# A change to a kernel

A Trainium2 kernel in raw Bass. Each change is traced through the code before it is run; then its result is given, and at the end why.

## The inputs

From the reference program:

~~~python
D_MODEL = 1024
BATCH = 1
SEQ = 512
DEPTH = 1
GRID_W = 64
CTX_LEN = 256
EPS = 1e-6
N_MOD = 6
SSD_EXPAND = 2
D_SSD = SSD_EXPAND * D_MODEL
SSD_HEADDIM = 64
SSD_HEADS = D_SSD // SSD_HEADDIM
SSD_GROUPS = 4
SSD_HPG = SSD_HEADS // SSD_GROUPS
SSD_STATE = 128
SSD_CONV = 3
SSD_CHUNK = 128
D_BC = SSD_GROUPS * SSD_STATE
D_XBC = D_SSD + 2 * D_BC
DT_MIN = 1e-3
DT_MAX = 1e-1
ATT_HEADS = 16
ATT_KV_HEADS = 4
ATT_GROUP = ATT_HEADS // ATT_KV_HEADS
ATT_HEADDIM = 64
WINDOW = 128
ATT_BLOCK = 128
D_Q = ATT_HEADS * ATT_HEADDIM
D_KV = ATT_KV_HEADS * ATT_HEADDIM
ROPE_BASE = 10000.0
D_FF = 2816
FFN_CONV = 3
N_BRANCH = 2
Z0 = 0
XBC0 = Z0 + D_SSD
DT0 = XBC0 + D_XBC
Q0 = DT0 + 2 * SSD_HEADS
K0 = Q0 + D_Q
V0 = K0 + D_KV
G0 = V0 + D_KV
D_IN = G0 + N_BRANCH * D_MODEL
CHUNK = 64
MEM_LEN = 256
NEG = -1e30
FOX_HEAD_DIM = 64
D_FOX = 3 * D_MODEL // 4
FOX_HEADS = D_FOX // FOX_HEAD_DIM
Q_BLOCK = 128
D_S5 = 3 * D_MODEL // 4
S5_GROUP = 16
S5_GROUPS = D_S5 // S5_GROUP
def setup_inputs(seed=0):
    out = dict(first_inputs(seed))
    for name, value in second_inputs(seed + 1).items():
        if name != "x":
            out[name + "_2"] = value
    return out
def setup_inputs(seed=0):
    import zlib
    import numpy as np
    out = dict(_drawn_inputs(seed))
    spreads = {}
    factors = {'ctx': 3.76,
     'b_mod': 5.101,
     'norm1_g': 4.253,
     'norm2_g': 3.496,
     'ssd_conv_b': 8.0,
     'ssd_d': 51.156,
     'ssd_norm_g': 6.457,
     'att_sink': 8.0,
     'ffn_conv_b': 8.0,
     'g_norm_2': 8.0,
     'g_mem_norm_2': 8.0,
     'g_final_2': 8.349,
     'b_merge_2': 41.701,
     'lam_re_2': 64.0,
     'lam_im_2': 64.0,
     'log_step_2': 62.712,
     's5_b_re_2': 64.0,
     's5_b_im_2': 64.0,
     's5_c_re_2': 64.0,
     's5_c_im_2': 64.0,
     'b_glu_2': 64.0}
    for name, (base, spread) in spreads.items():
        noise = np.random.default_rng([zlib.crc32(name.encode()), seed]).standard_normal(out[name].shape)
        drawn = base * np.exp(spread * noise) if base else spread * noise
        out[name] = __import__('jax').numpy.asarray(drawn.astype(out[name].dtype))
    for name, factor in factors.items():
        out[name] = (out[name] * factor).astype(out[name].dtype)
    return out
~~~

## The kernel

This version passes the check below. Parts that the changes do not touch are left out, as marked.

~~~python
from contextlib import ExitStack
import numpy as np
import concourse.bass as bass
from concourse import mybir
ALU = mybir.AluOpType
ACT = mybir.ActivationFunctionType
F32 = mybir.dt.float32
F32R = mybir.dt.float32r
BF16 = mybir.dt.bfloat16
AXX = mybir.AxisListType.X
P = 128
EPS = 1e-6
# ... lines 13 to 18 left out
VECS = [("bmod", 48), ("g1", 8), ("g2", 8), ("cw0", 24), ("cw1", 24), ("cw2", 24), ("cb", 24),
        ("sg", 16), ("fw0", 44), ("fw1", 44), ("fw2", 44), ("fb", 44), ("fg", 8), ("gn", 8),
        ("gm", 8), ("gf", 8), ("bmerge", 24), ("bglu", 6), ("lre", 24), ("lim", 24),
# ... lines 22 to 63 left out
        before, self.users[k] = self.users[k], use
# ... lines 65 to 87 left out
SHARE = {"dt": 2.4, "x1": 1.92, "state0": 6.34, "xbc0": 5.18, "xbc1": 13.1, "taps0": 0.36, "taps1": 0.01,
# ... lines 89 to 91 left out
         "q": 8.33, "qrot": 3.05, "gate": 15.43, "kst": 0.84, "fl": 8.62, "forget": 8.0, "fq": 3.12, "gf": 5.5,
         "qm": 5.45, "fv": 2.7, "fscore": 0.45, "fpt": 0.25, "fpv": 5.66, "mscore": 5.0, "gm": 6.05, "mpt": 1.56,
         "mpv": 2.33, "s5bar": 2.58, "s5pow": 1.5, "s5x": 8.48, "s5scan": 1.25, "s5tab": 5.23, "s5g": 4.62,
         "s5out": 6.33, "s5gelu": 2.6, "s5q": 5.92, "s5k": 1.02, "s5u": 0.94, "s5rot": 3.12, "s5back": 0.59,
# ... lines 96 to 131 left out
def tm_steps(name, nb, chunks, cost=3.0):
    out, tail = [], []
    for q in nb:
        for c in range(chunks):
            out.append((cost, tail + [("tm", name, q, c)]))
            tail = [("tmout", name, q, c)]
# ... lines 138 to 157 left out
def window_steps():
# ... lines 159 to 161 left out
    def scores(i):
        return [(SHARE["score"], [("score", i, j)]) for j in range(4)] + [(0.0, [("scored", i)])]
# ... lines 164 to 166 left out
    for i in range(16):
        t, n = apply(i), scores(i + 1) if i < 15 else []
        out += n[:1] + (apply(i - 1)[-1:] if i else []) + alternate(t[:-1], n[1:])
    return scores(0), out + apply(15)[-1:]
def q_steps(m):
    return [(SHARE["q"], [("q", m), ("qout", m)]), (SHARE["qrot"], [("qrot", m)])]
def gate_steps(i):
    return [(SHARE["gate"], [("gate", i), ("gateout", i)])]
def beside_window():
    out = []
    for kv in range(3):
        out += ([(SHARE["qrot"], [("qrot", 9)])] if kv == 1 else []) + [(SHARE["kst"], [("kst", kv + 1)])]
        a, b = q_steps(2 * kv + 2), q_steps(2 * kv + 3)
        out += a[:1] + b[:1] + a[1:] + gate_steps(2 * kv + 4) + b[1:] + (gate_steps(2 * kv + 5) if kv < 2 else [])
    out.insert(2, (0.0, [("root", "y")]))
    out.insert(6, (0.0, [("rms", "y")]))
    return out + sum((gate_steps(i) for i in range(9, 15)), [])
def powers_ops():
    ops = [("a", "first", 0)] + [("a", x, k) for k in (1, 2, 4) for x in ("re", "im")] + [("a", "turn", 0)]
    ops += [("z8", "phase", i) for i in range(3)]
    for tab in ("z8", "q8"):
        ops.append((tab, "first", 0))
        for k in (1, 2, 4):
# ... lines 190 to 227 stand in the diff
    o += [("mpt", 1, 0)] + s5(5, "g") + [("mscore", 2, 1)] + s5(4, "out") + [("mscored", 2), ("mscore", 3, 0), ("mpt", 1, 1)] + s5(4, "gelu")
    o += [("gm", 2), ("mpv", 1)] + s5(4, "tanh", "y") + s5(5, "q") + [("gmout", 2), ("mpt", 2, 0), ("mscore", 3, 1), ("mpt", 2, 1)]
    o += [("mscored", 3)] + s5(5, "x", "rot") + [("gm", 3)] + s5(5, "k") + [("mpv", 2)] + s5(5, "scan", "back", "hp") + [("mpt", 3, 0)]
    return o + [("gf", 5), ("gmout", 3), ("mpt", 3, 1)] + s5(5, "gelu") + [("gfout", 5), ("mpv", 3)] + s5(5, "tanh", "y") + [("yin",)] + s5(5, "out")
def states_and_z(g):
    out = merge(ssd_states(g), z_steps(g - 1))
    m = 4 * g - 2
    late = [("zgate", m), ("zsum", m - 1), ("zgate", m + 1)]
    for x in late:
        out.remove(x)
    i = out.index(("state", g, 0, 4)) + 1
    return out[:i] + late + out[i:]
AHEAD_OF = [
    (('mpair', 0), ('ypair5', 5)), (('fpair', 4), ('gs', 3)), (('fpair', 1), ('gs', 2)), (('mpair', 1), ('fpair', 1)),
    (('tmout', 'w_mv', 1, 0), ('H', 7)), (('mv', 1, 1), ('H', 1)), (('total', 'x2'), ('mv', 0, 1)),
    (('mv', 0, 0), ('root', 'x2')), (('mkout', 0), ('duo', ('up', 0), ('up', 22), 7)), (('h2', 0), ('mk', 2)),
    (('piece', 24), ('mod', 10, 1)), (('mod', 9, 3), ('os', 6)), (('rms', 'mem'), ('modt', 7)),
    (('root', 'mem'), ('modsel', 5)), (('memsq', 7), ('os', 1)), (('memsq', 6), ('piece', 6)),
    (('reload',), ('qpair', 3)), (('score', 12, 2), ('pt', 11, 1)), (('score', 11, 1), ('pt', 10, 0)),
    (('pt', 9, 3), ('gate', 9)), (('qrot', 6), ('pv', 7)), (('score', 8, 3), ('pt', 7, 2)),
    (('pt', 7, 1), ('score', 8, 1)), (('kst', 3), ('pt', 7, 0)), (('q', 6), ('scored', 7)),
    (('pt', 6, 0), ('pt', 6, 2)), (('gate', 7), ('qrot', 5)), (('pt', 5, 3), ('score', 6, 3)),
    (('pt', 5, 1), ('pt', 5, 3)), (('pt', 4, 0), ('score', 5, 2)), (('q', 5), ('pv', 3)), (('pt', 3, 3), ('q', 5)),
# ... lines 251 to 256 left out
    (('gateout', 2), ('qrot', 1)), (('qrot', 0), ('gateout', 0)), (('out', 3, 1), ('tmout', 'w_v', 0, 2)),
# ... lines 258 to 304 left out
def steps():
    mod = lambda j: [("mod", j, n) for n in range(4)]
    turned = lambda j: [("modsel", j), ("modout", j)]
    two = lambda name, j: [(name, 2 * j), (name, 2 * j + 1)]
    o = [("init",), ("norm1",), ("bring",)] + mod(0)[:2] + [("total", "in"), ("root", "in")] + mod(0)[2:] + [("modt", 0)]
    o += turned(0) + [("rms", "in")] + two("hv", 0) + two("h1", 0) + mod(1) + [("modt", 1)] + turned(1) + [("dtx", 0)]
    o += two("hv", 1) + two("h1", 1) + [("dtx", 1)] + mod(2) + [("modt", 2)] + turned(2) + [("dtx", 2)]
    o += two("hv", 2) + two("h1", 2) + [("by root", 6), ("dtx", 3)] + mod(3) + [("modt", 3)] + turned(3)
    o += [("dtx", 4), ("hv", 6), ("hv", 7), ("dtx", 5)] + two("h1", 3) + [("dtx", 6), ("dtx", 7)]
# ... lines 314 to 319 left out
    o += merge(ssd_states(3), z_steps(2)) + merge(ssd_chunks(3), kv_steps())
    z = [s for _, t in z_steps(3) for s in t]
    o += z[:-3] + [("rope",)] + z[-3:]
    o += [("a2",), ("q", 0), ("ysum",), ("q", 1), ("fence", "ssd"), ("qout", 0), ("qrot", 8), ("kst", 0)]
    o += [("qout", 1), ("gate", 0), ("gateout", 0), ("qrot", 0), ("gate", 1), ("gateout", 1), ("qrot", 1), ("gate", 2), ("gateout", 2)]
    first, rest = window_steps()
    o += [s for _, t in first for s in t] + [("gate", 3), ("gateout", 3)] + merge(rest, beside_window())
    o += [("fence", "att"), ("gate", 15)] + [("qpair", k) for k in range(8)] + [("gateout", 15), ("reload",)]
    ahead, behind = weighted_mods()
    for m in range(8):
        o += ahead["oa", m] + [("oa", m), ("ypair", 2 * m), ("ypair", 2 * m + 1)] + behind["oa", m]
    mem = [[("memsq", k) for k in range(8)], [("total", "mem")], [("rms", "mem")]] + [[("memh", k), ("memh", k + 1)] for k in range(0, 8, 2)]
    o += [("memload",)]
    for m in range(8):
        o += ahead["os", m] + [("os", m)] + behind["os", m] + {0: mem[0], 2: mem[1], 3: [("root", "mem")], 4: mem[2], 5: mem[3] + mem[4], 6: mem[5] + mem[6]}.get(m, [])
    for m in range(8):
        o += ahead["wout", m] + [("sums", "x1", m - 1)] * (m > 0) + [("wout", m)] + behind["wout", m]
    o += [("memout",), ("fence", "mix"), ("root", "x1"), ("mk", 0), ("total", "x1"), ("mk", 1), ("rms", "x1"), ("mk", 2), ("h2", 0), ("mk", 3), ("h2", 1)]
    o += sum(([("h2", k)] * (k > 1) + [("duo", ("up", 0), ("up", 22), k)] for k in range(8)), []) + [("mkout", m) for m in range(4)]
    for m in range(22):
        o += [("up", m), ("up", 22 + m), ("act", m)]
    o += sum(([("sums", "x2", m - 1)] * (m > 0) + [("down", m)] + [("memin",)] * (m == 1) + [("s5num",)] * (m == 3) for m in range(8)), [])
    o += [("sums", "x2", 7), ("root", "x2"), ("mv", 0, 0), ("mv", 0, 1), ("total", "x2"), ("memback",), ("tmout", "w_mv", 0, 0), ("tmout", "w_mv", 0, 1)]
    o += [("mv", 1, 0), ("rms", "x2"), ("H", 0), ("H", 1), ("H", 2), ("mv", 1, 1)]
# ... lines 344 to 350 stand in the diff
    for m in range(2, 6):
        o += [("gs", m)] + parts[m - 2] if m < 4 else []
    o += parts[2] + [("gs", 4)] + parts[3] + [("gs", 5)]
    for m in range(6):
        o += [("glu", m)] + [("spair", m - 1)] * (m > 0)
    o += [("spair", 5)] + gates_of_branches()
    o += [("o2", 0), ("join", 6), ("join", 7), ("o2", 1), ("o2", 2), ("o2", 3), ("xback",)] + [("o2", k) for k in range(4, 8)]
    o += [("tile", 0), ("tile", 1), ("o2t", 2), ("tile", 2), ("o2t", 3), ("tile", 3)]
    return o
def gates_of_branches():
    o = []
    built = {(0, 0): (0, 1), (0, 1): (2, 3)}
    for j in range(4):
        for q in range(3):
            if (q, j) in SEVEN:
                i = max(t for t, s in enumerate(o) if s[0] == "proj")
                o[i:i] = [("weight sum", q, j, 0)] + [("quarter", 4)] * ((q, j) == (2, 0))
                o += [("weight sum", q, j, 1)]
                for i in range(4):
                    o += [("seven", q, j, i)] + [("join", 2 * j + i - 3)] * (q == 0 and i in (1, 2))
                o += [("proj", q, 2 * j), ("proj", q, 2 * j + 1)]
                continue
            for m in (2 * j, 2 * j + 1):
                made = [("quarter", n) for n in built.get((q, m), ())]
# ... lines 375 to 382 left out
def gemm_of(s):
# ... lines 384 to 398 left out
    one = {"z": ("w_z", 8, "hT"), "gate": ("w_g", 8, "hT"), "oa": ("w_oa", 8, "qp"), "os": ("w_os", 16, "yp"),
           "wout": ("w_out", 8, "mp"), "up": ("w_up", 8, "h2"), "down": ("w_down", 22, "pr"), "u": ("w_u", 8, "H"),
           "fq": ("w_fqk", 8, "H"), "gf": ("w_gf", 8, "H"), "qm": ("w_qm", 8, "H"), "gm": ("w_gm", 8, "H"),
           "gs": ("w_gs", 8, "H"), "glu": ("w_glu", 6, "yg5")}.get(k)
    return (one[0], s[1], one[1], one[2], LAT) if one else None
def blocks_of(s):
# ... lines 405 to 414 left out
    if s[0] == "fl":
# ... lines 416 to 419 left out
    if s[0] == "tm" and s[3] == 0:
# ... lines 421 to 426 left out
class Plan:
    def __init__(self):
# ... lines 429 to 446 left out
        for t, s in enumerate(self.order):
            mine = blocks_of(s)
            if mine:
                done += sum(b[2] for b in mine)
                more = done + AHEAD - (s[0] in ("tm", "duo"))
# ... lines 452 to 473 left out
def program(nc, A, out, plan, before):
    ctx = ExitStack()
    with ctx:
# ... lines 477 to 510 left out
        def sbuf(name, shape, kb, dt=F32):
            return nc.alloc_sbuf_tensor_at(name, shape, dt, offset=384 + int(kb * 1024))
# ... lines 513 to 602 left out
        ym = sbuf("ym", [P, 4, L], 114)
        fhead = [sbuf(f"fhead{i}", [P, 2, L], 114 + 8 * i) for i in (0, 1)]
        vf = sbuf("vf", [P, 4, 768], 134)
        Pf = sbuf("Pf", [P, 2, 1280], 146)
        ffs = sbuf("ffs", [12, 4, L], 146)
        PTf = sbuf("PTf", [P, 1280], 156)
        PTg = [sbuf("PTg", [P, 896], 130), sbuf("PTh", [P, 384], 50)]
        smf = sbuf("smf", [P, 8, 4], 161)
        frows = sbuf("frows", [P, L], 162, F32R)
        fold, pickf = sbuf("fold", [P, 32], 155), sbuf("pickf", [P, 32], 161.375, F32R)
        eyes, fmask = sbuf("eyes", [P, 192], 133.5, BF16), sbuf("fmask", [P, 192], 161.5, BF16)
        uT = sbuf("uT", [P, 2, L], 50)
        Kt, bpad = sbuf("Kt", [P, 2, 128], 110), sbuf("bpad", [P, 2, 4, 2, 16], 111)
        y8 = [sbuf("y8a", [P, L], 112), sbuf("y8b", [P, L], 221.25)]
        apow, arev = sbuf("apow", [P, 2, 24, 9], 164), sbuf("arev", [P, 2, 24, 8], 165.75)
        cc, bbar = sbuf("cc", [P, 2, 24, 16], 167.25), sbuf("bbar", [P, 2, 24, 16], 170.25)
        z8, q8 = sbuf("z8", [P, 2, 24, 8], 173.5), sbuf("q8", [P, 2, 24, 8], 175)
        rot = sbuf("rot", [P, 2, 2, 256], 176.5)
        magm = sbuf("magm", [P, 2, 2, 4, 64], 180.5)
        u8 = sbuf("u8", [P, 3, L], 184.5)
        Qc = sbuf("Qc", [P, 2, 4, 9, 16], 190.5)
        ptmp = sbuf("ptmp", [P, 576], 195)
        BA, Gx = sbuf("BA", [P, 2, 4, 128], 197.25), sbuf("Gx", [P, 2, 4, 128], 201.25)
        Tp = sbuf("Tp", [P, 8, 128], 205.25)
# ... lines 627 to 633 stand in the diff
        smm = sbuf("smm", [P, 8, 4], 161.25)
        ysv = sbuf("ysv", [P, 6, L], 134)
        sg5 = sbuf("sg5", [P, 6, L], 174)
        yg5_h, yg5_l = sbuf("yg5_h", [P, 6, L], 122, F32R), sbuf("yg5_l", [P, 6, L], 162, F32R)
        ysp_h, ysp_l = sbuf("ysp_h", [P, 6, L], 90, F32R), sbuf("ysp_l", [P, 6, L], 102, F32R)
        Z5 = sbuf("Z5", [P, 2, L], 218)
        yf2_h, yf2_l = sbuf("yf2_h", [P, 6, L], 150, F32R), sbuf("yf2_l", [P, 6, L], 186, F32R)
        ym2_h, ym2_l = sbuf("ym2_h", [P, 4, L], 202, F32R), sbuf("ym2_l", [P, 4, L], 210, F32R)
        gt2 = sbuf("gt2", [P, 8, L], 170)
        in_time = lambda k: ysv[:, k, :].rearrange("p (t j) -> p j t", j=64)
        as_time = lambda x: x.rearrange("p (j t) -> p j t", t=8)
        quads = lambda x: x.rearrange("p (i j) -> p i j", j=64)
        X2 = sbuf("X2", [P, 4, 1024], 134)
        T_h = [sbuf(f"T{n}h", [P, 4, 256], kb, F32R)[:, :, :] for n, kb in enumerate((134, 142, 50))] + [H_h[:, 0:4, 256:512]]
        T_l = [sbuf(f"T{n}l", [P, 4, 256], kb, F32R)[:, :, :] for n, kb in enumerate((138, 146, 198))] + [H_l[:, 0:4, 256:512]]
        tq = sbuf("tq", [P, 3, 4, 256], 162)
        part = sbuf("part", [P, 4, 256], 218)
        xrow = sbuf("xrow", [P, 4, 512], 134)
        o2h, o2l = sbuf("o2h", [P, 5, 1024], 58, F32R), sbuf("o2l", [P, 5, 1024], 78, F32R)
        gains = sbuf("gains", [P, 1024], 198)
        squares = sbuf("squares", [P, 2, 512], 98)
        sum4 = small("sum4", [P, 4, 2])
        mp2_h = sbuf("mp2_h", [P, 8, L], 114, F32R)
# ... lines 657 to 702 left out
        def fscores(h, n):
            a = 128 if n == 1 else 0
            return ps[:, bank_of(("fscore", h, 0 if n == 1 else n)), a:a + (n + 1) * 128]
# ... lines 706 to 739 left out
        def fence(engine, name):
            told = {"PE": [turned, ssd_done, sums_done] if name == "ssd" else [], "ACT": [x_high, a_moved, a_func, a_step], "DVE": [v_xlow, v_moved, v_made, v_step], "POOL": [p_xlow, p_made, p_step]}
            table.points["at fence", name, engine.name] = sum((x.so_far() for x in told[engine.name]), []) or engine.here()
        def others(engine, name):
            for e in FOUR:
                engine.wait_ge(at("at fence", name, e.name))
        def tensor_program():
# ... lines 747 to 848 left out
            def token_major(s):
# ... lines 850 to 853 left out
                p = plan.first["tm", name, q, 0]
# ... lines 855 to 872 left out
            for s in plan.order:
# ... lines 874 to 897 left out
                elif k == "duo":
                    two, q = s[1:3], s[3]
                    hi, lo = PAIR[gemm_of(two[0])[3]]
                    for x in two:
# ... lines 902 to 905 left out
                    PE.wait_ge(at("pair", gemm_of(two[0])[3], q))
                    for x in two:
# ... lines 908 to 912 left out
                    for x in two:
# ... lines 914 to 967 left out
                elif k == "mv":
# ... lines 969 to 974 left out
                    for c in (0, 1):
                        use = ("tm", "w_mv", n, c)
# ... lines 977 to 983 left out
                    for c in (0, 1):
                        use = ("tm", "w_mv", n, c)
# ... lines 986 to 1125 left out
                elif k == "tm":
# ... lines 1127 to 1142 left out
                elif k == "fence":
                    if s[1] == "ssd":
                        fence(PE, "ssd")
                    elif s[1] == "att":
                        fence(PE, "att")
                        ring_of_gemms[0] = G7
                    elif s[1] == "mix":
                        fence(PE, "mix")
                    elif s[1] == "two":
                        fence(PE, "two")
                        ring_of_gemms[0] = G01
                    elif s[1] == "glu":
                        fence(PE, "glu")
# ... lines 1156 to 1159 left out
                elif k == "score":
# ... lines 1161 to 1179 left out
                    last.then_inc(*scores_done.mark(("scores", i, j)))
# ... lines 1181 to 1201 left out
                elif k == "s5g":
                    m = s[1]
                    for q in (0, 1):
                        b = bank((s, q), OLDEST)
                        PE.wait_ge(at("B powers", m, q))
# ... lines 1207 to 1209 left out
                elif k == "s5k":
# ... lines 1211 to 1213 left out
                    PE.wait_ge(at("C powers", m))
# ... lines 1215 to 1232 left out
                elif k == "s5out":
# ... lines 1234 to 1244 left out
                    last.then_inc(*s5_done.mark(("s5 out", m)))
                elif k == "fl":
                    narrow(s, 12, "H", LAT)
                elif k == "fscore":
# ... lines 1249 to 1252 left out
                    banks = [bank(("fscore", h, FGROUP[g][0]), OLDEST) for h in pair]
                    PE.wait_ge(at("fq", p))
                    PE.wait_ge(at("fq", 6 + p))
                    PE.wait_ge(at("forget rows"))
# ... lines 1257 to 1275 left out
                elif k == "fpv":
# ... lines 1277 to 1280 left out
                    for kb in range(4):
                        for h in (2 * m, 2 * m + 1):
                            PE.wait_ge(at("fPT", h, kb))
                            hp = (h % 2) * 64
                            last = e.matmul(ps[hp:hp + 64, b, kb * 128:L], vf[:, kb, h * 64:(h + 1) * 64], fcol(h, kb), start=(kb == 0), stop=(kb == 3))
                    last.then_inc(*mixed.mark(("fattended", m)))
                elif k == "mscore":
                    _, h, n = s
                    b = bank(s, OLDEST)
                    PE.wait_ge(at("qm", h))
                    PE.wait_ge(at("memory back"))
# ... lines 1292 to 1316 left out
        def scalar_program():
# ... lines 1318 to 1360 left out
            for t, s in enumerate(plan.order):
                k = s[0]
                split_high(plan.upto[t])
                if k == "init":
                    ACTE.wait_ge(at("vectors"))
                    e.activation(tmp16[:, :], V("c", 0, 16), ACT.Tanh, scale=0.5).then_inc(*a_func.mark(("tanh c",)))
# ... lines 1367 to 1430 left out
                elif k == "conv":
                    _, g, i = s
                    for t0, t1 in gemm_of(("xbc", g, i))[4]:
# ... lines 1434 to 1437 left out
                        e.activation(sq[:, j, 0:t1 - t0], dst, ACT.Tanh).then_inc(*a_func.mark(("tanh", "x") + key))
# ... lines 1439 to 1477 left out
                elif k == "zgate":
# ... lines 1479 to 1482 left out
                    e.activation(sq[:, i, :], ps[:, bank_of((src, 0)), :], ACT.Tanh, scale=0.5).then_inc(*a_func.mark(("tanh z", m)))
# ... lines 1484 to 1491 left out
                elif k == "tmout":
# ... lines 1493 to 1495 left out
                    ACTE.wait_ge(at("gemm", ("tm",) + s[1:]))
# ... lines 1497 to 1499 left out
                    e.copy(d[:, c, q * 256:(q + 1) * 256], ps[:, bank_of(("tm",) + s[1:]), 0:256]).then_inc(
                        *a_moved.mark(("out of", ("tm",) + s[1:]), ("token major", name, q, c)))
# ... lines 1502 to 1512 left out
                elif k == "fence":
                    fence(ACTE, s[1])
                    if s[1] == "two":
# ... lines 1516 to 1532 left out
                elif k == "qrot" and s[1] < 8:
                    m = s[1]
                    ACTE.wait_ge(at("rotated", m))
                    if m >= 4:
                        for j in range(4):
                            ACTE.wait_ge(at("scores", 4 * (m // 2 - 2) + 3, j))
# ... lines 1539 to 1556 left out
                elif k == "gateout":
                    i, src = s[1], ("gate", s[1])
                    ACTE.wait_ge(at("gemm", src, 0))
                    if i >= 6:
                        for j in range(4):
                            ACTE.wait_ge(at("scores", 3 if i < 9 else 7 if i < 12 else 11, j))
                    e.activation(gt[:, i, :], ps[:, bank_of((src, 0)), :], ACT.Tanh, scale=0.5).then_inc(*a_func.mark(("gate made", i), ("out of", (src, 0))))
                elif k == "reload":
                    ACTE.wait_ge(at("gemm", ("gate", 15), 0))
                    for i in range(4):
                        e.dma_start(yraw[:, 4 * i:4 * i + 4, :], A["ysc"][:, 4 * i:4 * i + 4, :]).then_inc(*y_back[i].mark(("y back", i)))
# ... lines 1568 to 1570 left out
                elif k == "ypair":
                    j = s[1]
                    high_part("yp", j, yraw[:, j, :], *at("y back", j // 4))
# ... lines 1574 to 1592 left out
                elif k == "act":
# ... lines 1594 to 1596 left out
                    e.activation(ub[:, i, :], ua[:, slot("ua", m), :], ACT.Tanh).then_inc(*a_func.mark(("tanh u", m)))
# ... lines 1598 to 1635 left out
                elif k == "fqout":
                    m, src = s[1], ("fq", s[1])
# ... lines 1638 to 1643 left out
                    e.mul(fboth(p, i), ps[:, b, :], 1.0 if i else 0.125).then_inc(*a_moved.mark(("out of", (src, 0)), ("fq", m)))
                elif k == "forget":
                    fu, fw, fn, fl = (ffs[:, i, :] for i in range(4))
                    softplus("forget", fl, fu, fw, fn)
# ... lines 1648 to 1655 left out
                elif k == "s5gelu":
                    m = s[1]
                    i = take(ACTE, sq_ring, ("gelu", m))
                    y = ps[:, bank_of(("s5out", m)), :]
                    ACTE.wait_ge(at("s5 out", m))
                    e.activation(sq[:, i, :], y, ACT.Square).then_inc(*a_func.mark(("y5 squared", m)))
                elif k == "s5tanh":
                    m = s[1]
                    i = slot("sq", ("gelu", m))
                    ACTE.wait_ge(at("gelu argument", m))
                    e.activation(sq[:, i, :], sq[:, i, :], ACT.Tanh, scale=0.7978845608028654).then_inc(*a_func.mark(("gelu tanh", m)))
                elif k == "fscore":
# ... lines 1668 to 1671 left out
                    for n in FGROUP[g]:
                        for h in (2 * p, 2 * p + 1):
                            drained = {0: (), 1: (("out of", ("fscore", h, 0)),)}.get(n, (("out of", ("fscore", h, n)),))
# ... lines 1675 to 1678 left out
                elif k == "fscored":
# ... lines 1680 to 1690 left out
                elif k == "fout":
                    j = s[1]
                    ACTE.wait_ge(at("fattended", j))
                    e.copy(yf[:, j, :], ps[:, bank_of(("fpv", j)), :]).then_inc(*a_moved.mark(("out of", ("fpv", j)), ("fox", j)))
                elif k in ("gfout", "gmout"):
                    m = s[1]
                    src = ("gf", m) if k == "gfout" else ("gm", m)
                    i = take(ACTE, sq_ring, src)
                    ACTE.wait_ge(at("gemm", src, 0))
                    e.activation(sq[:, i, :], ps[:, bank_of((src, 0)), :], ACT.Tanh, scale=0.5).then_inc(*a_func.mark(("tanh gate", src)))
                elif k == "qmout":
                    m, src = s[1], ("qm", s[1])
                    ACTE.wait_ge(at("gemm", src, 0))
                    e.mul(ym[:, m, :], ps[:, bank_of((src, 0)), :], float(128) ** -0.5).then_inc(*a_moved.mark(("out of", (src, 0)), ("qm", m)))
# ... lines 1705 to 1727 left out
                elif k == "gs":
# ... lines 1729 to 1731 left out
                    e.activation(sq[:, i, :], ps[:, bank_of((s, 0)), :], ACT.Tanh, scale=0.5).then_inc(*a_func.mark(("tanh gs", m)))
                elif k == "ypair5":
                    ACTE.wait_ge(at("y5 back"))
                    high_part("yg5", s[1], in_time(s[1]))
                elif k == "glu":
# ... lines 1737 to 1739 left out
                    e.activation(Z5[:, i, :], ps[:, bank_of((s, 0)), :], ACT.Tanh, scale=0.25, bias=V("bglu", m)).then_inc(
                        *a_func.mark(("tanh glu", m), ("out of", (s, 0))))
# ... lines 1742 to 1749 left out
                elif k == "gl":
# ... lines 1751 to 1756 left out
                    e.activation(gt2[:, i, :], ps[:, bank_of((s, 0)), :], ACT.Tanh, scale=0.5, bias=V("bmerge", q * 8 + m)).then_inc(
                        *a_func.mark(("tanh gl", q, m), ("out of", (s, 0))))
# ... lines 1759 to 1766 left out
                elif k == "seven":
# ... lines 1768 to 1777 left out
                    elif i == 3:
                        for h in (1, 0):
# ... lines 1780 to 1782 left out
                            e.activation(x, x, ACT.Tanh, scale=0.5, bias=V("bmerge", q * 8 + m)).then_inc(*a_func.mark(("tanh gl", q, m)))
# ... lines 1784 to 1816 left out
        def vector_program():
# ... lines 1818 to 1957 left out
            def cmul(q, o, a, z, n, tmp):
                zr = z[0].unsqueeze(2).to_broadcast([P, 24, n])
                zi = z[1].unsqueeze(2).to_broadcast([P, 24, n])
                tt(tmp, a[1 - q], zi, ALU.mult)
                tt(o[q], a[q], zr, ALU.mult)
                tt(o[q], o[q], tmp, ALU.add if q else ALU.subtract)
            def square_phase(*events):
                tt(K(14), K(13), K(13), ALU.mult)
                tt(K(15), K(12), K(12), ALU.mult)
                tt(K(15), K(15), K(14), ALU.subtract)
                after_last()
                e.scalar_tensor_tensor(out=K(16), in0=K(12), scalar=2.0, in1=K(13), op0=ALU.mult, op1=ALU.mult).then_inc(*v_step.mark())
                after_last()
                e.tensor_copy(K(12), K(15)).then_inc(*v_step.mark())
                after_last()
                e.tensor_copy(K(13), K(16)).then_inc(*v_step.mark(*events))
            def power_step(op, *events):
                name, kind, k = op
                part = lambda t, q, a, b: t[:, q, :, a:b]
                if name == "a" and kind == "first":
                    e.memset(apow[:, 0, :, 0], 1.0).then_inc(*v_step.mark())
                    e.memset(apow[:, 1, :, 0], 0.0).then_inc(*v_step.mark())
                    tt(apow[:, 0, :, 1], K(2), K(6), ALU.mult)
# ... lines 1981 to 1987 stand in the diff
                        e.tensor_copy(arev[:, :, :, t], apow[:, :, :, 7 - t]).then_inc(*v_made.mark(*[("factor powers",)] * (t == 7)))
                elif kind == "phase":
                    if k == 0:
                        for o, a in ((K(12), K(6)), (K(13), K(5))):
                            after_last()
                            e.tensor_copy(o, a).then_inc(*v_step.mark())
                    square_phase()
                else:
                    tab = z8 if name == "z8" else q8
                    if kind == "first":
                        e.memset(tab[:, 0, :, 0], 1.0).then_inc(*v_step.mark())
# ... lines 1999 to 2005 stand in the diff
                k = s[0]
                split_low(plan.upto[t])
                if k == "init":
                    DVE.wait_ge(at("vectors"))
                    e.memset(cs_[:, :], 0.0).then_inc(*v_made.mark())
                    DVE.wait_ge(at("tanh c"))
                    after_last()
                    e.scalar_tensor_tensor(out=cs_[:, 0:16], in0=tmp16[:, :], scalar=1.0, in1=V("c", 0, 16), op0=ALU.add, op1=ALU.mult).then_inc(
                        *v_made.mark())
                    after_last()
                    e.tensor_scalar(cs_[:, 0:16], cs_[:, 0:16], 0.5, None, ALU.mult).then_inc(*v_made.mark(("silu c",)))
                    for n, w in [(n, 24) for n in CW] + [(n, 22) for n in FW] + [("bmerge", 24), ("bglu", 6)]:
                        e.tensor_scalar(V(n, 0, w), V(n, 0, w), 0.5, None, ALU.mult).then_inc(
                            *v_made.mark(*[("vectors halved",)] * (n == "bglu")))
                    e.tensor_tensor(V("gn", 0, 8), V("gn", 0, 8), V("fg", 0, 8), ALU.mult).then_inc(*v_made.mark())
                    DVE.wait_ge(at("constants"))
                    e.tensor_copy(maskb[:, 0, :], ident).then_inc(*v_made.mark())
                    e.tensor_copy(maskb[:, 1:3, :].rearrange("p a b -> p (a b)"), cst[:, 512:768]).then_inc(*v_made.mark(("bf16 masks",)))
                    after_last()
                elif k == "norm1":
                    for j in range(1, 8):
                        DVE.wait_ge(at("square", "in", j - 1) + at("square", "in", j))
                        after_last()
                        e.tensor_tensor(acc1[:, :], acc1[:, :] if j > 1 else sq1[:, slot("sq1", ("in", 0)), :],
# ... lines 2030 to 2055 left out
                elif k == "modout":
# ... lines 2057 to 2059 left out
                    if j < 4:
                        b, two = bank_of(("mod", j)), slice(2 * j, 2 * j + 2)
# ... lines 2062 to 2067 left out
                        e.scalar_tensor_tensor(out=A1[:, two, :], in0=modS[:, 8 + 2 * j:10 + 2 * j, :], scalar=1.0,
# ... lines 2069 to 2159 left out
                elif k == "conv":
                    _, g, i = s
                    for t0, t1 in gemm_of(("xbc", g, i))[4]:
# ... lines 2163 to 2165 left out
                        DVE.wait_ge(at("tanh", "x", *key))
# ... lines 2167 to 2225 left out
                elif k == "zgate":
# ... lines 2227 to 2229 left out
                    silu_of(z, ps[:, bank_of((src, 0)), :], at("tanh z", m), ("out of", (src, 0)))
# ... lines 2231 to 2267 left out
                elif k == "fence":
                    fence(DVE, s[1])
                    if s[1] == "two":
                        DVE.wait_ge(at("x read"))
                        DVE.wait_ge(at("memory back"))
# ... lines 2273 to 2291 left out
                elif k == "score":
# ... lines 2293 to 2295 left out
                    row_max(S, scores_row(i, j)[1], at("scores", i, j), ("row max", i, j))
# ... lines 2297 to 2356 left out
                elif k == "act":
                    m = s[1]
                    x = ub[:, slot("ub", m), :]
                    DVE.wait_ge(at("tanh u", m))
# ... lines 2361 to 2441 left out
                elif s == ("s5bar", 0):
                    fre = K(10).unsqueeze(2).to_broadcast([P, 24, 16])
                    fim = K(11).unsqueeze(2).to_broadcast([P, 24, 16])
                    t = vtmp[:, 0:384].rearrange("p (a b) -> p a b", b=16)
                    b0 = bbar[:, 0, 0:24, :]
                    DVE.wait_ge(at("s5 in"))
# ... lines 2448 to 2450 left out
                elif k == "s5bar":
                    fre = K(10).unsqueeze(2).to_broadcast([P, 24, 16])
                    fim = K(11).unsqueeze(2).to_broadcast([P, 24, 16])
                    t = vtmp[:, 0:384].rearrange("p (a b) -> p a b", b=16)
# ... lines 2455 to 2461 left out
                elif k == "s5pow":
                    i = s[1]
                    power_step(powers_ops()[i], *[("phase powers",)] * (i == N_POW - 1))
                elif k == "s5q":
                    m = s[1]
                    if m:
                        DVE.wait_ge(at("s5 out", m - 1))
# ... lines 2469 to 2483 left out
                elif k == "s5rot":
                    m = s[1]
                    tre, tim = rot[:, m % 2, 0, :], rot[:, m % 2, 1, :]
                    x = ps[:, bank_of(("s5x", m)), :]
                    DVE.wait_ge(at("driven", m))
                    DVE.wait_ge(at("turns", m))
# ... lines 2490 to 2505 left out
                elif k == "s5back":
                    m = s[1]
                    tre, tim = rot[:, m % 2, 0, :], rot[:, m % 2, 1, :]
# ... lines 2509 to 2512 left out
                    e.tensor_tensor(half(W_(1), 1), half(W_(3), 0), tim, ALU.mult).then_inc(*v_step.mark(("turns read", m)))
                elif k == "s5hp":
                    m = s[1]
                    DVE.wait_ge(at("turns read", m))
                    if m:
                        DVE.wait_ge(at("s5 out", m - 1))
# ... lines 2519 to 2524 left out
                elif k == "s5gelu":
                    m = s[1]
                    y, q = ps[:, bank_of(("s5out", m)), :], sq[:, slot("sq", ("gelu", m)), :]
# ... lines 2528 to 2530 left out
                    e.tensor_tensor(q, q, y, ALU.mult).then_inc(*v_step.mark(("gelu argument", m)))
                elif k == "s5y":
                    m = s[1]
                    y, q = ps[:, bank_of(("s5out", m)), :], sq[:, slot("sq", ("gelu", m)), :]
                    DVE.wait_ge(at("gelu tanh", m))
                    if m >= 2:
                        DVE.wait_ge(at("y5 stored", m - 2))
                    e.scalar_tensor_tensor(out=y8[m % 2][:, :], in0=q, scalar=1.0, in1=y, op0=ALU.add, op1=ALU.mult).then_inc(
                        *v_moved.mark(("out of", ("s5out", m)), ("s5 y", m), ("free", "sq", ("gelu", m))))
                elif k == "fl":
                    DVE.wait_ge(at("gemm", s, 0))
                    e.tensor_scalar(ffs[:, 3, :], ps[0:12, bank_of((s, 0)), :], -1.0, V("bfc")[0:12, :], ALU.mult, ALU.subtract).then_inc(
                        *v_moved.mark(("out of", (s, 0)), ("forget logits",)))
                elif k == "forget":
                    fu, fw, fn, fl = (ffs[:, i, :] for i in range(4))
                    DVE.wait_ge(at("forget logits"))
                    softplus("forget", fl, fu, fw, fn)
                    after_last()
                    e.tensor_tensor_scan(fu, ones[0:12, 0:1].to_broadcast([12, L]), fl, 0.0, ALU.mult, ALU.add).then_inc(*v_step.mark())
                    e.tensor_tensor(fold[:, :], ident[:, 0:32], ident[:, 32:64], ALU.add).then_inc(*v_step.mark())
                    after_last()
                    DVE.wait_ge(at("forget rows clear"))
# ... lines 2553 to 2560 left out
                    for r in (slice(0, 64), slice(64, 128)):
                        e.tensor_copy(eyes[r, 64:128], ident[r, r]).then_inc(*v_step.mark())
                        e.tensor_copy(fmask[r, 0:128], maskb[0:64, 2, :]).then_inc(*v_step.mark())
                        e.tensor_copy(fmask[r, 128:192], maskb[64:128, 2, 64:128]).then_inc(
                            *v_made.mark(*[("forget rows",)] * (r.start == 64)))
                elif k == "fscore":
# ... lines 2567 to 2573 left out
                elif k == "fscored":
# ... lines 2575 to 2585 left out
                elif k == "gfout":
                    m, src = s[1], ("gf", s[1])
                    x = sq[:, slot("sq", src), :]
                    silu_of(x, ps[:, bank_of((src, 0)), :], at("tanh gate", src), ("out of", (src, 0)))
# ... lines 2590 to 2606 left out
                elif k == "gmout":
                    h, src = s[1], ("gm", s[1])
                    DVE.wait_ge(at("tanh gate", src))
# ... lines 2610 to 2617 left out
                elif k == "gs":
                    m = s[1]
                    DVE.wait_ge(at("tanh gs", m))
# ... lines 2621 to 2625 left out
                elif k == "glu":
                    m = s[1]
                    i = slot("z5", m)
                    DVE.wait_ge(at("tanh glu", m))
# ... lines 2630 to 2673 left out
                elif k == "weight sum":
# ... lines 2675 to 2677 left out
                    front, back = slice(0, 512), slice(512, 1024)
                    DVE.wait_ge(at("raw free", p + i - 2))
                    if i == 0:
                        DVE.wait_ge(at("landed", p))
                        DVE.wait_ge(at("landed", p + 1))
                        e.tensor_tensor(c[:, front], b[:, back], a[:, back], ALU.add).then_inc(*v_step.mark())
                        after_last()
                        e.tensor_tensor(c[:, back], c[:, front], a[:, front], ALU.subtract).then_inc(*v_made.mark(("landed", p + 2)))
                    else:
                        e.tensor_tensor(d[:, front], a[:, front], b[:, back], ALU.subtract).then_inc(*v_step.mark(("raw free", p)))
                        after_last()
                        e.tensor_tensor(d[:, back], b[:, front], c[:, back], ALU.subtract).then_inc(
# ... lines 2690 to 2718 left out
                elif k == "proj":
                    q, m = s[1:]
                    i = slot("gr", (q, m))
                    DVE.wait_ge(at("tanh gl", q, m))
# ... lines 2723 to 2733 left out
                elif k == "tile":
                    c = s[1]
                    y, r0, a, r = (nst[:, i, c:c + 1] for i in range(4))
                    if c == 0:
                        DVE.wait_ge(at("x back"))
# ... lines 2739 to 2764 left out
        def pool_program():
# ... lines 2766 to 2798 left out
            for t, s in enumerate(plan.order):
# ... lines 2800 to 2804 left out
                elif k == "fence":
                    fence(POOL, s[1])
                    if s[1] != "two":
                        others(POOL, s[1])
                elif s == ("u", 0):
# ... lines 2810 to 2812 left out
                    e.memset(frows[:, :].bitcast(F32), 0.0).then_inc(*p_made.mark(("forget rows clear",)))
# ... lines 2814 to 2861 left out
                elif k == "s5tab":
# ... lines 2863 to 2868 left out
                    POOL.wait_ge(at("factor powers"))
# ... lines 2870 to 2876 left out
                    e.tensor_tensor(o(0), o(0), tmp, ALU.subtract).then_inc(*p_step.mark(("B powers", m, 0)))
# ... lines 2878 to 2881 left out
                    e.tensor_tensor(o(1), o(1), tmp, ALU.add).then_inc(*p_step.mark(("B powers", m, 1)))
                    zz = lambda q: z8[:, q, n, :].unsqueeze(2).to_broadcast([P, 4, 8, 8])
                    qq = lambda q: q8[:, q, n, :].unsqueeze(3).to_broadcast([P, 4, 8, 8])
                    r = lambda q: rot[:, m % 2, q, :].rearrange("p (i a b) -> p i a b", a=8, b=8)
                    tmp = ptmp[:, 0:256].rearrange("p (i a b) -> p i a b", a=8, b=8)
                    POOL.wait_ge(at("phase powers"))
                    if m >= 2:
                        POOL.wait_ge(at("turns read", m - 2))
# ... lines 2890 to 2901 left out
                    for q in (0, 1):
                        e.tensor_copy(magm[:, m % 2, q, :, 1:64], pk_[:, 4, n].unsqueeze(2).to_broadcast([P, 4, 63])).then_inc(
                            *p_step.mark(*[("turns", m)] * q))
                elif k == "s5q":
                    m = s[1]
                    pair = lambda q: cc[:, q, 4 * m:4 * m + 4, :].unsqueeze(2).to_broadcast([P, 4, 9, 16])
                    a = lambda q: apow[:, q, 4 * m:4 * m + 4, :].unsqueeze(3).to_broadcast([P, 4, 9, 16])
                    tmp = ptmp[:, :].rearrange("p (a b c) -> p a b c", b=9, c=16)
                    POOL.wait_ge(at("factor powers"))
                    POOL.wait_ge(at("B bar"))
                    if m:
                        POOL.wait_ge(at("s5 out", m - 1))
# ... lines 2914 to 2922 left out
                    e.tensor_tensor(Qc[:, 1], Qc[:, 1], tmp, ALU.subtract).then_inc(*p_step.mark(("C powers", m)))
# ... lines 2924 to 2938 left out
        def sync_program():
# ... lines 2940 to 2965 left out
            for t, s in enumerate(plan.order):
# ... lines 2967 to 3017 left out
                elif k == "memback":
# ... lines 3019 to 3021 left out
                    e.dma_start(mk[:, :, :], mk0[:, :, :]).then_inc(*kv_back.mark(("memory back",)))
# ... lines 3023 to 3039 left out
                elif k == "s5load":
                    others(SP, "two")
# ... lines 3042 to 3044 left out
                    e.dma_start(flat(dd5), A["s5dd"]).then_inc(*s5_in.mark(("s5 in",)))
# ... lines 3046 to 3049 left out
                elif k == "s5u":
                    m = s[1]
                    SP.wait_ge(at("u stored", m))
                    if m >= 3:
                        SP.wait_ge(at("s5 out", m - 3))
# ... lines 3055 to 3057 left out
                elif k == "s5k":
# ... lines 3059 to 3062 left out
                    if m:
                        SP.wait_ge(at("s5 out", m - 1))
# ... lines 3065 to 3070 left out
                elif k == "s5y":
                    m = s[1]
                    SP.wait_ge(at("s5 y", m))
# ... lines 3074 to 3077 left out
                elif k == "yin":
# ... lines 3079 to 3081 left out
                    e.dma_start(ysv[:, :, :], A["yd"].rearrange("m g c t j -> (g c) m (t j)")).then_inc(*y5_in.mark(("y5 back",)))
                elif k == "xback":
                    others(SP, "glu")
                    SP.wait_ge(at("gemm", ("gl", 2, 7), 0))
                    e.dma_start(X2[:, :, :], A["xsc"]).then_inc(*x_back.mark(("x back",)))
# ... lines 3087 to 3101 left out
def kernel(**inputs):
# ... lines 3103 to 3163 left out
    vec = {
# ... lines 3165 to 3168 left out
        "gm": cols(I["g_mem_norm_2"][0]), "gf": cols(I["g_final_2"]), "bmerge": cols(I["b_merge_2"][0]),
# ... lines 3170 to 3215 left out
~~~

## The check

Each version is built for the chip and then run in the instruction-level simulator with its race detector on. The run must end, and the outputs must be finite and agree with the reference within bounds. A version can fail by a data race, a semaphore race, a deadlock, NaN or inf, wrong values, a read of memory that it has not written, or a refusal by the build. The simulator fills memory that was never written with NaN and refuses most reads of bytes that still belong to an earlier tile.

## Change 1, to the kernel above

~~~diff
--- before.py
+++ after.py
@@ -190,38 +190,38 @@
             ops += [(tab, "re", k), (tab, "im", k), (tab, "square", k)]
     return ops
 N_POW = len(powers_ops())
+def powers(a, b):
+    return [("s5pow", i) for i in range(a, b)]
 def second_block_steps():
     tm, tmout = (lambda n, c: ("tm", "w_fv", n, c)), (lambda n, c: ("tmout", "w_fv", n, c))
-    pw = lambda a, b: [("s5pow", i) for i in range(a, b)]
+    pw = powers
     s5 = lambda m, *names: [("s5" + n, m) for n in names]
     fq = lambda m: [("fq", m), ("fqout", m)]
     def turns(p):
         return [("fpt", h, kb) for kb in range(4) for h in (2 * p, 2 * p + 1)]
+    def scores(p, *between):
+        between = between + ((),) * (3 - len(between))
+        return [("fscore", p, 0), *between[0], ("fscore", p, 1), *between[1], ("fscore", p, 2), *between[2]]
     o = [("fq", 0), ("s5zero",)] + [("s5u", m) for m in range(3)]
-    o += [("s5bar", 0), ("fq", 6), ("s5bar", 1), ("fqout", 0), ("fqout", 6)]
-    o += [tm(0, 0)] + pw(0, 1) + [tmout(0, 0), tm(0, 1)] + pw(1, 3) + [tmout(0, 1), tm(0, 2)] + pw(3, 4)
-    o += [tmout(0, 2), tm(0, 3)] + pw(4, 6) + [tmout(0, 3), ("fq", 1)] + pw(6, 8) + [("fqout", 1)]
-    o += [("fscore", 0, 0)] + pw(8, 9) + [("fscore", 0, 1)] + pw(9, 10) + [("fscore", 0, 2)] + pw(10, 11)
-    o += [("fq", 7), ("fscored", 0)] + pw(11, 13) + [("fqout", 7)] + pw(13, 15) + [("fq", 2)] + pw(15, 17) + [("fqout", 2)]
-    o += turns(0)[:4] + pw(17, 18) + turns(0)[4:] + pw(18, 19)
-    o += [("fscore", 1, 0)] + pw(19, 20) + [("fscore", 1, 1)] + pw(20, 21) + [("fscore", 1, 2)] + pw(21, 23)
-    o += [("fq", 8), ("fscored", 1)] + pw(23, 25) + [("fqout", 8), ("fpv", 0)] + pw(25, 26) + [("gf", 0), ("fout", 0)] + pw(26, 28)
-    o += [("gfout", 0)] + pw(28, 29) + turns(1) + pw(29, N_POW) + s5(0, "tab", "q")
-    o += [("fscore", 2, 0), ("fscore", 2, 1), ("fscore", 2, 2), ("fq", 3), ("fscored", 2), ("fqout", 3)] + s5(0, "g")
-    o += [tm(1, 0)] + s5(0, "x") + [tmout(1, 0), tm(1, 1), tmout(1, 1), tm(1, 2), tmout(1, 2)] + s5(0, "k") + [tm(1, 3)] + s5(0, "rot")
-    o += [tmout(1, 3), ("fpv", 1)] + s5(0, "scan") + [("fq", 9), ("fout", 1), ("fqout", 9)] + s5(0, "back", "hp") + s5(1, "tab")
-    o += [("gf", 1)] + s5(1, "g") + [("gfout", 1)] + turns(2)
-    o += [("fscore", 3, 0), ("fscore", 3, 1), ("fscore", 3, 2)] + s5(0, "out") + [("fq", 4)] + s5(0, "gelu") + [("fscored", 3)]
-    o += s5(0, "tanh") + [("fqout", 4)] + s5(0, "y") + s5(1, "q") + [("fpv", 2)] + s5(1, "k") + [("s5u", 3)] + s5(1, "x")
-    o += [("fq", 10), ("fout", 2)] + s5(1, "rot") + [("fqout", 10), ("gf", 2), ("gfout", 2)] + turns(3) + s5(1, "scan", "back", "hp")
-    o += [("fscore", 4, 0), ("fscore", 4, 1), ("fscore", 4, 2), tm(2, 0)] + s5(2, "tab") + [("fscored", 4), tmout(2, 0), tm(2, 1)]
-    o += s5(2, "g") + [tmout(2, 1)] + s5(1, "out") + [tm(2, 2)] + s5(1, "gelu") + [tmout(2, 2), tm(2, 3), tmout(2, 3)] + s5(1, "tanh")
-    o += [("fpv", 3), ("fq", 5)] + s5(1, "y") + s5(2, "q") + [("fout", 3), ("fqout", 5)] + s5(2, "k") + [("s5u", 4)] + s5(2, "x")
-    o += [("gf", 3), ("gfout", 3), ("fq", 11)] + s5(2, "rot") + [("fqout", 11)] + turns(4) + s5(2, "scan", "back") + s5(3, "tab") + s5(2, "hp")
-    o += [("fscore", 5, 0), ("fscore", 5, 1), ("fscore", 5, 2), ("qm", 0), ("fscored", 5)] + s5(3, "g") + [("qmout", 0), ("fpv", 4)]
-    o += s5(2, "out") + [("qm", 1), ("fout", 4)] + s5(2, "gelu") + [("qmout", 1), ("gf", 4)] + s5(2, "tanh") + [("gfout", 4)] + s5(2, "y")
-    o += s5(3, "q") + turns(5) + s5(3, "k") + [("s5u", 5)] + s5(3, "x") + [("qm", 2)] + s5(3, "rot") + [("qmout", 2)]
-    o += s5(3, "scan", "back", "hp") + s5(4, "tab") + [("fpv", 5), ("qm", 3)] + s5(4, "g") + [("fout", 5), ("qmout", 3)]
+    o += [("fq", 6), ("s5bar", 0), ("s5bar", 1), ("fqout", 0), ("fqout", 6)]
+    o += [tm(0, 0)] + pw(20, 22) + [tmout(0, 0), tm(0, 1)] + pw(22, 24) + [tmout(0, 1), tm(0, 2)] + pw(24, 26)
+    o += [tmout(0, 2), tm(0, 3)] + pw(26, 28) + [tmout(0, 3), ("fq", 1)] + pw(28, N_POW) + [("fqout", 1)]
+    o += scores(0) + [("fq", 7), ("fscored", 0), ("fqout", 7), ("fq", 2)] + turns(0) + [("fqout", 2)]
+    o += [("fq", 8)] + scores(1, [("fqout", 8)]) + [("gf", 0), ("fscored", 1), ("fpv", 0), ("fout", 0), ("gfout", 0)] + s5(0, "tab", "q")
+    o += [("fq", 3)] + turns(1) + [("fqout", 3), tm(1, 0)]
+    o += scores(2, [tmout(1, 0)]) + [tm(1, 1), ("fscored", 2), tmout(1, 1)] + s5(0, "g") + [tm(1, 2), tmout(1, 2), tm(1, 3), tmout(1, 3)]
+    o += s5(0, "x") + [("fpv", 1), ("fout", 1)] + s5(0, "rot", "k") + [("fq", 9)] + s5(0, "scan") + [("fqout", 9)] + turns(2)
+    o += s5(0, "back", "hp") + s5(1, "tab") + [("gf", 1)]
+    o += scores(3, [("gfout", 1)]) + [("fq", 4), ("fscored", 3), ("fqout", 4)] + s5(1, "g") + s5(0, "out") + s5(1, "q")
+    o += [("fpv", 2), ("fout", 2), ("fq", 10)] + s5(0, "gelu", "tanh") + [("fqout", 10)] + s5(0, "y") + turns(3) + [("gf", 2)]
+    o += scores(4, [("gfout", 2)]) + s5(1, "x") + [tm(2, 0), ("fscored", 4), tmout(2, 0)] + s5(1, "rot", "k") + [("s5u", 3), tm(2, 1), tmout(2, 1)]
+    o += s5(1, "scan") + [tm(2, 2), tmout(2, 2)] + s5(1, "back", "hp") + [tm(2, 3), tmout(2, 3)] + s5(2, "tab") + [("fpv", 3), ("fout", 3), ("fq", 5)]
+    o += [("fqout", 5)] + s5(2, "g") + s5(1, "out") + s5(2, "q") + turns(4) + [("gf", 3)] + s5(1, "gelu") + [("gfout", 3)] + s5(1, "tanh") + [("fq", 11)]
+    o += scores(5, [("fqout", 11)]) + s5(1, "y") + s5(2, "x") + [("qm", 0), ("fscored", 5)] + s5(2, "rot") + [("qmout", 0)] + s5(2, "k")
+    o += [("s5u", 4), ("fpv", 4), ("fout", 4)] + s5(2, "scan") + [("gf", 4)] + s5(2, "back") + s5(3, "tab") + s5(2, "hp") + [("gfout", 4)] + turns(5)
+    o += [("qm", 1)] + s5(3, "g") + [("qmout", 1)] + s5(2, "out") + s5(3, "q") + s5(2, "gelu") + [("qm", 2)] + s5(3, "x") + s5(2, "tanh")
+    o += [("qmout", 2)] + s5(2, "y") + s5(3, "rot") + [("qm", 3)] + s5(3, "k") + [("s5u", 5)] + s5(3, "scan") + [("qmout", 3), ("fpv", 5)]
+    o += s5(3, "back", "hp") + s5(4, "tab") + [("fout", 5)] + s5(4, "g")
     o += [("mscore", 0, 0), ("mscore", 0, 1)] + s5(3, "gelu", "out") + [("mscored", 0)] + s5(4, "q") + [("gm", 0)] + s5(3, "tanh")
     o += [("mscore", 1, 0), ("mpt", 0, 0)] + s5(3, "y") + [("gmout", 0), ("mpt", 0, 1), ("mscore", 1, 1)] + s5(4, "rot", "k", "x")
     o += [("mscored", 1)] + s5(4, "scan") + [("mpv", 0)] + s5(4, "back", "hp") + [("gm", 1)] + s5(5, "tab") + [("mscore", 2, 0), ("gmout", 1)]
@@ -344,7 +344,7 @@
     o += sum(([("H", k + 1)] * (2 <= k < 7) + [("duo", ("u", 0), ("u", 1), k)] for k in range(8)), [])
     o += [("tmout", "w_mv", 1, 0), ("tmout", "w_mv", 1, 1)] + [("u", 0), ("u", 1), ("fin", 0), ("fin", 1), ("u", 2), ("fin", 2), ("fin", 3)]
     o += [("fin", 4), ("fin", 5)] + [("xturn", 0, c) for c in range(4)] + [("fin", 6), ("fin", 7), ("u", 3)] + [("xturn", 1, c) for c in range(4)]
-    o += [("fence", "two"), ("fl",), ("s5load",), ("forget",), ("u", 4), ("u", 5)] + second_block_steps()
+    o += powers(0, 20) + [("fence", "two"), ("fl",), ("s5load",), ("forget",), ("u", 4), ("u", 5)] + second_block_steps()
     o += [("gs", 0), ("gs", 1), ("fence", "glu")]
     parts = [[("fpair", k) for k in range(4)], [("fpair", 4), ("fpair", 5), ("mpair", 0), ("mpair", 1)],
              [("mpair", 2), ("mpair", 3), ("ypair5", 0), ("ypair5", 1)], [("ypair5", k) for k in range(2, 6)]]
@@ -627,7 +627,7 @@
         Wk = sbuf("Wk", [P, 4, L], 209.25)
         Hp = sbuf("Hp", [P, 2, 4, 2, 64], 217.25)
         braw = sbuf("braw", [P, 2, 24, 16], 209.25)
-        vtmp = sbuf("vtmp", [P, 576], 215)
+        vtmp, ztmp = sbuf("vtmp", [P, 576], 215), sbuf("ztmp", [P, 96], 100)
         dd5 = small("dd5", [P, 6, 16])
         Pq = sbuf("Pq", [P, 8, LC], 122)
         PTm = sbuf("PTm", [P, 2, L], 130)
@@ -1981,7 +1981,7 @@
                     tt(apow[:, 1, :, 1], K(2), K(5), ALU.mult)
                 elif name == "a" and kind in ("re", "im"):
                     cmul(int(kind == "im"), (part(apow, 0, k + 1, 2 * k + 1), part(apow, 1, k + 1, 2 * k + 1)), (part(apow, 0, 1, k + 1), part(apow, 1, 1, k + 1)),
-                         (apow[:, 0, :, k], apow[:, 1, :, k]), k, vtmp[:, 0:24 * k].rearrange("p (a b) -> p a b", b=k))
+                         (apow[:, 0, :, k], apow[:, 1, :, k]), k, ztmp[:, 0:24 * k].rearrange("p (a b) -> p a b", b=k))
                 elif kind == "turn":
                     after_last()
                     for t in range(8):
@@ -1999,7 +1999,7 @@
                         e.memset(tab[:, 1, :, 0], 0.0).then_inc(*v_step.mark())
                     elif kind in ("re", "im"):
                         cmul(int(kind == "im"), (part(tab, 0, k, 2 * k), part(tab, 1, k, 2 * k)), (part(tab, 0, 0, k), part(tab, 1, 0, k)), (K(12), K(13)), k,
-                             vtmp[:, 0:24 * k].rearrange("p (a b) -> p a b", b=k))
+                             ztmp[:, 0:24 * k].rearrange("p (a b) -> p a b", b=k))
                     else:
                         square_phase(*events)
             for t, s in enumerate(plan.order):
~~~

### Trace

1. The diff by hunk.
 - `powers(a, b)` replaces the local `pw`. The order of the second block is rewritten, with a `scores(p, *between)` helper that places steps between the three `fscore` groups.
 - In `steps()`, `powers(0, 20)` goes in front of `("fence", "two")`.
 - `ztmp` is added at 100 KiB, [128, 96] fp32, 384 bytes per partition.
 - Both `cmul` calls in `power_step` take their temporary from `ztmp` instead of `vtmp`.

2. Count of the power steps. `a` gives first, six re/im and turn, indices 0 to 7. The three phase steps are 8 to 10. `z8` has first plus three triples, 11 to 20, and `q8` has 21 to 30, so N_POW is 31. The new order runs 0-19, then 20-21, 22-23, 24-25, 26-27 and 28-30. Every index occurs once and in order, and ("phase powers",) still falls on 30. The cut at 20 leaves only the last `z8` square behind the fence. This closes.

3. Size of `ztmp`. The largest k is 4, and `ztmp[:, 0:24 * k]` then takes 96 elements, exactly the width. Each `cmul` writes `tmp` by its first `tt` before the third reads it. The operands are SBUF fp32 on the Vector engine, which is legal. Nothing is read before it is written here.

4. Do the early power steps read numbers that exist? They read K(2), K(5) and K(6). `("s5num",)` stands after `("down", 3)`, well in front, so on the printed order the numbers come earlier; its body is left out. `s5bar` now follows the phase steps, which overwrite K(12) to K(16). The printed part of `s5bar` reads only K(10) and K(11). No clash is printed.

5. Do the early writes land on living data? `apow` is at 164, `arev` at 165.75 and `z8` at 173.5, with `ztmp` at 100 to 100.375. All are now written before the DVE's waits at fence "two". The tiles of the feed-forward phase at those addresses are left out. Among the printed tiles over 100 KiB, `ysp_h` (90 to 102) and `squares` (98 to 102) are used after fence "glu". No printed line shows an overlap in time, and the place stays open as a risk of a race.

6. Recurrence of the S5 groups. `s5q` waits for ("s5 out", m - 1): the new order has out 0 before q 1, out 1 before q 2 and out 2 before q 3. `s5hp` waits for the same event: hp 1 follows out 0, hp 2 follows out 1, hp 3 follows out 2. `s5u` m waits for s5 out m - 3: u 3 follows out 0, u 4 follows out 1, u 5 follows out 2. `s5tab` m waits for ("turns read", m - 2): tab 2 follows back 0 and tab 3 follows back 1. `s5y` follows its own `s5tanh` each time. These close.

7. Fox scores against the q and k projections. The PE at a `fscore` step of pair p issues
 `PE.wait_ge(at("fq", p))`
 `PE.wait_ge(at("fq", 6 + p))`.
 The event is marked on ScalarE, in `fqout`: `e.mul(fboth(p, i), ...)` marks `("fq", m)`. By pair:
 - p = 0 needs 0 and 6. Both fqouts stand behind `s5bar` 1, before `scores(0)`.
 - p = 1 needs 1 and 7. fqout 1 is before `scores(0)`, fqout 7 before `turns(0)`.
 - p = 2 needs 2 and 8. fqout 2 follows `turns(0)`, and fqout 8 lies inside `scores(1)`, a pair early.
 - p = 3 needs 3 and 9. fqout 3 follows `turns(1)`, fqout 9 precedes `turns(2)`.
 - p = 4 needs 4 and 10. Both precede `scores(4)`.
 - p = 5 needs 5 and 11. fqout 5 is early enough, but fqout 11 is in `scores(5, [("fqout", 11)])`.

8. Expansion of the last one: ("fscore", 5, 0), ("fqout", 11), ("fscore", 5, 1), ("fscore", 5, 2). The PE at ("fscore", 5, 0) waits for ("fq", 11). Does ScalarE reach fqout 11 without needing those scores? Its program walks `plan.order` and has its own `elif k == "fscore"` branch, which goes `for n in FGROUP[g]:` over both heads of the pair with `drained` naming ("out of", ("fscore", h, n)). That marks the score banks as drained, so it consumes the scores of group 0 of pair 5. The lines with its exact wait (in 1668 to 1671 and 1675 to 1678) are left out, but an instruction that drains a score bank has to wait for the matmul that fills it.

9. The cycle is then: PE's scores of (5, 0) wait for ScalarE's fqout 11. ScalarE's fqout 11 stands behind its own instructions for ("fscore", 5, 0). Those wait for PE's scores, directly or through the DVE's row maximum. The Trainium skill describes ScalarE's queue as strict FIFO, so fqout 11 cannot overtake. The old order had `("fqout", 11)` before `turns(4)` and all of `fscore` 5, so this wait was met there.

10. Could something move fqout 11 forward? `AHEAD_OF` holds pairs that reorder steps, and part of its list is left out. No printed pair names `('fqout', 11)`, and the diff adds none. The use of `scores(1, [("fqout", 8)])` is safe only because 8 belongs to pair 2; 11 belongs to pair 5 itself.

11. Weighing. The cycle at pair 5 holds on every schedule unless a hidden reorder pair lifts it. The early power writes at 164 to 175 KiB and `ztmp` could race earlier in the run, but no printed line supports that. The forecast is that PE and ScalarE wait on each other at ("fscore", 5, 0).

Verdict before the run: it deadlocks (chance of passing: 24 in 100).

### Result

The version deadlocked.

~~~text
DeadlockException: Deadlock detected!
simulate(): machine quiescent with 76 timeline(s) still parked — deadlock:
  core 0 I-14868: parked on SemWait { wait: SyncWait { sync_type: semaphore, id: 117, ant_name: Some("v_step"), wait_mode: sem_ge_imm, wait_value: Some(722), wait_reg: None }, receive_overhead_ns: 8 }
  core 0 I-18601: parked on SemWait { wait: SyncWait { sync_type: semaphore, id: 105, ant_name: Some("scores_done"), wait_mode: sem_ge_imm, wait_value: Some(107), wait_reg: None }, receive_overhead_ns: 7 }
[cut]
~~~

## Trying a fix

Steps 7 to 9 found it. Likely reading: DVE is parked on scores_done 107 in ("fscore", 5, 0), and ScalarE on v_step 722 behind it; PE's wait falls in the cut. ("fqout", 11) must precede that step; no other printed `scores` call delays its own pair.

~~~diff
--- before.py
+++ after.py
@@ -218,5 +218,5 @@
     o += s5(1, "scan") + [tm(2, 2), tmout(2, 2)] + s5(1, "back", "hp") + [tm(2, 3), tmout(2, 3)] + s5(2, "tab") + [("fpv", 3), ("fout", 3), ("fq", 5)]
     o += [("fqout", 5)] + s5(2, "g") + s5(1, "out") + s5(2, "q") + turns(4) + [("gf", 3)] + s5(1, "gelu") + [("gfout", 3)] + s5(1, "tanh") + [("fq", 11)]
-    o += scores(5, [("fqout", 11)]) + s5(1, "y") + s5(2, "x") + [("qm", 0), ("fscored", 5)] + s5(2, "rot") + [("qmout", 0)] + s5(2, "k")
+    o += [("fqout", 11)] + scores(5) + s5(1, "y") + s5(2, "x") + [("qm", 0), ("fscored", 5)] + s5(2, "rot") + [("qmout", 0)] + s5(2, "k")
     o += [("s5u", 4), ("fpv", 4), ("fout", 4)] + s5(2, "scan") + [("gf", 4)] + s5(2, "back") + s5(3, "tab") + s5(2, "hp") + [("gfout", 4)] + turns(5)
     o += [("qm", 1)] + s5(3, "g") + [("qmout", 1)] + s5(2, "out") + s5(3, "q") + s5(2, "gelu") + [("qm", 2)] + s5(3, "x") + s5(2, "tanh")
~~~

ScalarE now reaches ("fqout", 11) straight after the product ("fq", 11), before any score of pair 5, so PE's wait for that event can be met. The patch adds no tile or step. The bank of ("s5out", 1) is still held across turns(4) and scores(5) until `s5y` 1, and a bank choice in a left-out line could close another cycle there. A race of the early power writes could also show later. Passing is more likely than not. Chance of passing: 74 in 100.

The patched version passed the check.

The run confirms that with `("fqout", 11)` in front of `scores(5)` the version passes; the patched version was not run on a chip. The patch cures the fault: an order that could not complete now can. It gives up the placing of that step between the score groups of pair 5, and no other step moves. The doubt about the bank of `("s5out", 1)` closed no cycle in this order. Reading the two parked waits as DVE's and ScalarE's leans on left-out lines.

## Why change 1 failed

The rule comes from the code: every engine walks `plan.order`, so a step that one engine waits for must not stand, on the engine that marks it, behind work that needs the waiting step's result.

Before the change `("fqout", 11)` stood ahead of `turns(4)`, and so ahead of each score of pair 5.

A chip would be harmed too (not run): the waits form a real cycle. The Trainium skill's page on debugging hangs names an unsatisfiable set of semaphore waits as a cause of hangs.

The trace in hindsight. The forecast was right about the deadlock and its place. One clause of step 2 is false as worded: the cut at 20 leaves not only the last `z8` square behind the fence but also all ten `q8` steps, 21 to 30. The forecast does not rest on it. A recount gives 31 power steps, with index 20 the last `z8` square, and `ztmp` 96 elements wide.

Step 8 rested on left-out lines for ScalarE's wait on the scores, and step 10 on a partly hidden `AHEAD_OF`. The run of the patched version bears both out: moving that one step was enough.

The doubt of step 5, early power writes and `ztmp` at 100 KiB landing on living data, is settled for the simulator. The patched version keeps those lines and passes, so no such race was found there. The parked `v_step` wait was not predicted in particular.

To carry over. When a step list shared by all engines is reordered, check for each wait that the step which marks the event does not stand, on its own engine, behind work that needs the waiting step's result, and expand helpers that slip steps between parts of a group, checking which pair the inserted index feeds.
